# A change to a kernel

A Trainium2 kernel in raw Bass. Each change is traced through the code before it is run; then its result is given, and at the end why.

## The inputs

From the reference program:

~~~python
D_MODEL = 2048
BATCH = 1
SEQ = 256
DEPTH = 1
CHUNK = 64
HEAD_DIM = 64
N_HEADS_SWA = 16
N_KV_SWA = 4
N_HEADS_FOX = 16
WINDOW = 128
WINDOW_CHUNKS = WINDOW // CHUNK
Q_BLOCK = 128
ROPE_THETA = 10000.0
D_FF = 5632
CONV_W = 3
EPS = 1e-5
NEG_INF = -1e30
MIX_WIDTH = (N_HEADS_SWA + N_HEADS_FOX) * HEAD_DIM
SWA_Q = N_HEADS_SWA * HEAD_DIM
SWA_KV = N_KV_SWA * HEAD_DIM
FOX_W = N_HEADS_FOX * HEAD_DIM
IN_SPLITS = (SWA_Q, SWA_KV, SWA_KV, FOX_W, FOX_W, FOX_W, N_HEADS_FOX)
IN_WIDTH = SWA_Q + 2 * SWA_KV + 3 * FOX_W + N_HEADS_FOX
kernel_name = "hymba_swa_sink_fox_convffn"
_drawn_inputs = setup_inputs
def setup_inputs(seed: int = 0) -> dict:
    key = jax.random.key(seed)
    ks = jax.random.split(key, 14)
    f32 = jnp.float32
    x = jax.random.normal(ks[0], (BATCH, SEQ, D_MODEL), f32)
    norm_mix = 1.0 + 0.02 * jax.random.normal(ks[1], (DEPTH, D_MODEL), f32)
    w_in = jax.random.normal(ks[2], (DEPTH, D_MODEL, IN_WIDTH), f32) * D_MODEL ** -0.5
    sinks = 0.5 * jax.random.normal(ks[3], (DEPTH, N_HEADS_SWA), f32)
    b_f = jax.random.uniform(ks[4], (DEPTH, N_HEADS_FOX), f32, 1.0, 5.0)
    w_o = jax.random.normal(ks[5], (DEPTH, MIX_WIDTH, D_MODEL), f32) * MIX_WIDTH ** -0.5
    norm_ffn = 1.0 + 0.02 * jax.random.normal(ks[6], (DEPTH, D_MODEL), f32)
    w_up = jax.random.normal(ks[7], (DEPTH, D_MODEL, 2 * D_FF), f32) * D_MODEL ** -0.5
    conv_w = jax.random.normal(ks[8], (DEPTH, CONV_W, 2 * D_FF), f32) * CONV_W ** -0.5
    conv_b = 0.01 * jax.random.normal(ks[9], (DEPTH, 2 * D_FF), f32)
    w_down = jax.random.normal(ks[10], (DEPTH, D_FF, D_MODEL), f32) * D_FF ** -0.5
    norm_final = 1.0 + 0.02 * jax.random.normal(ks[11], (D_MODEL,), f32)
    return {"x": x, "norm_mix": norm_mix, "w_in": w_in, "sinks": sinks, "b_f": b_f,
            "w_o": w_o, "norm_ffn": norm_ffn, "w_up": w_up, "conv_w": conv_w,
            "conv_b": conv_b, "w_down": w_down, "norm_final": norm_final}
def setup_inputs(seed=0):
    import zlib
    import numpy as np
    out = dict(_drawn_inputs(seed))
    spreads = {}
    factors = {'norm_mix': 5.78, 'sinks': 8.0, 'norm_ffn': 3.85, 'conv_b': 8.0, 'norm_final': 2.909}
    for name, (base, spread) in spreads.items():
        noise = np.random.default_rng([zlib.crc32(name.encode()), seed]).standard_normal(out[name].shape)
        drawn = base * np.exp(spread * noise) if base else spread * noise
        out[name] = __import__('jax').numpy.asarray(drawn.astype(out[name].dtype))
    for name, factor in factors.items():
        out[name] = (out[name] * factor).astype(out[name].dtype)
    return out
~~~

## The kernel

This version passes the check below. Parts that the changes do not touch are left out, as marked.

~~~python
import numpy as np
import concourse.bass as bass
from concourse import mybir
from contextlib import ExitStack
F32 = mybir.dt.float32
R32 = mybir.dt.float32r
ALU = mybir.AluOpType
ACT = mybir.ActivationFunctionType
AX = mybir.AxisListType
P = 128
D = 2048
S = 256
KB = D // P
MT = S // P
HD = 64
NKV = 4
NH = 16
F = 5632
FB = F // P
EPS = 1e-5
QSCALE = HD ** -0.5
COL_QA, COL_KA, COL_VA = 0, 1024, 1280
COL_QF, COL_KF, COL_VF, COL_F = 1536, 2560, 3584, 4608
RING = 4
WARM = 9
LEAD = 3
TILE = 1024
VA_COLS = 256 + NH
SLOT = 4 * VA_COLS
QUADS = 4
UP_STEPS = FB // 2
QUAD_STEPS = 13
UP_DVE_STEPS = 4
GROUPS = D // 512
DOWN_TILES = FB // 2
T_KA = 4
T_QUAD = 8
QUAD_TILES = 16
T_WOA = T_QUAD + QUADS * QUAD_TILES
WOA_UNITS = 3
T_WOB = T_WOA + 4 * WOA_UNITS
WO_UNITS = 8
T_UP = T_WOB + 4 * (WO_UNITS - WOA_UNITS)
UP_TILES = 8
T_DOWN = T_UP + UP_STEPS * UP_TILES
HALF = 768
T_END = T_DOWN + GROUPS * DOWN_TILES
WOA_ORDER = [(u, kt) for kt in (0, 2, 1, 3) for u in range(WOA_UNITS)]
SLOTS_LOOP = {0: ["S0"], 2: ["S1"], 3: ["T0"], 4: ["V0", "S2"], 5: ["T1"], 6: ["V1", "S3"], 7: ["T2"],
              8: ["V2"], 9: ["T3"], 10: ["V3"]}
SLOTS_TAIL = {0: ["S0"], 1: ["S1"], 2: ["S2"], 3: ["T0", "S3"], 4: ["V0", "T1"], 5: ["V1", "T2"],
              6: ["V2", "T3"], 7: ["V3"]}
BIAS_SLOTS = [4, 5, 6, 8, 9, 10, 12, 13]
def at_slot(slots, s, kind):
    return [int(e[1]) for e in slots.get(s, []) if e[0] == kind]
class Steps:
    def __init__(self, eng, sem):
        self.eng, self.sem, self.base, self.k, self.i, self.per = eng, sem, 0, 0, 0, 0
    def loop(self, i, first, per):
        self.base, self.k = self.base + self.k - first * per, 0
        self.i, self.per = i, per
    def end(self, passes_end):
        assert self.k == self.per, f"steps per pass: {self.k}"
        self.base, self.k, self.i, self.per = self.base + passes_end * self.per, 0, 0, 0
    def done(self, ins):
        ins.then_inc(self.sem, 1)
        self.k += 1
    def wait(self):
        self.eng.wait_ge(self.sem, self.i * self.per + (self.base + self.k))
class Sbuf:
    def __init__(self, nc):
        self.nc, self.cursor = nc, (nc.sbuf_base + 63) // 64 * 64
# ... lines 73 to 76 left out
def program(nc, x, norm_mix, w_in, sinks, b_f, w_o, norm_ffn, w_up, conv_w, conv_b, w_down, norm_final,
            ident_c, tri_c, mask_a_c, mask_b_c, cos_c, sin_c, out):
    ctx = ExitStack()
    with ctx:
        sbuf = Sbuf(nc)
        sb = sbuf.place
        def ps(name, shape):
            return ctx.enter_context(nc.psum_tensor(name, shape, F32))
        def sem(name):
            return ctx.enter_context(nc.semaphore(name))
# ... lines 87 to 93 left out
        ident = sb("ident", [P, P])
        ones = sb("ones", [P, P])
        cst = sb("cst", [P, 384])
# ... lines 97 to 115 left out
        cos_r = sb("cos_r", [P, S])
        sin_r = sb("sin_r", [P, S])
        swap = sb("swap", [P, 2, S])
        rope_a = sb("rope_a", [P, 2, S])
        r1b = sb("r1b", [P, S])
        mask_a = sb("mask_a", [P, 384])
        mask_b = sb("mask_b", [P, 384])
        fg = sb("fg", [P, 8, MT, NH])
        nlf_hi = sb("nlf_hi", [P, MT, NH], R32)
        nlf_lo = sb("nlf_lo", [P, MT, NH], R32)
        ident_r = sb("ident_r", [NH, NH], R32)
        nft_hi = sb("nft_hi", [NH, S], R32)
        nft_lo = sb("nft_lo", [NH, S], R32)
        fcum = sb("fcum", [P, MT, NH])
        fq = sb("fq", [P, MT, 4])
        nsink = sb("nsink", [P, MT, NH])
        nsq = sb("nsq", [P, MT, 4])
        stat = sb("stat", [P, 4, 5, 4])
        bf_b = sb("bf_b", [P, NH])
# ... lines 135 to 142 left out
        key_bias = sb("key_bias", [P, NH, 384])
# ... lines 144 to 160 left out
        sc_ps = ps("sc_ps", [P, 2, 512])
        tr_ps = ps("tr_ps", [P, 2, 512])
        pv_ps = ps("pv_ps", [P, 512])
        x_banks = [acc[0][:], acc[2][:], acc[1][:], sc_ps[:, 0], sc_ps[:, 1], tr_ps[:, 0], tr_ps[:, 1], pv_ps[:]]
        d_w = [sem(f"d_w{i}") for i in range(RING)]
        d_x = [sem(f"d_x{i}") for i in range(4)]
        d_id, d_nrm, d_cnv, d_cst, d_gf, d_out = (sem(n) for n in (
            "d_id", "d_nrm", "d_cnv", "d_cst", "d_gf", "d_out"))
        hi_done, lo_done, mm_done = sem("hi_done"), sem("lo_done"), sem("mm_done")
        act_step, dve_step, pool_step = sem("act_step"), sem("dve_step"), sem("pool_step")
        cst_t, cst_c = sem("cst_t"), sem("cst_c")
        x_t, xhi, xlo = sem("x_t"), sem("xhi"), sem("xlo")
        evac_d, evac_a = sem("evac_d"), sem("evac_a")
        ones_s = sem("ones_s")
        rms1_root, rms1_done, diag_done, rms1_ps, r1b_done = (sem(n) for n in (
            "rms1_root", "rms1_done", "diag_done", "rms1_ps", "r1b_done"))
        f_abs, f_ln, nlf_s, fcum_ps, fcum_s, nft_ps, nft_hi_s, nft_lo_s, bias_ps, bias_s = (sem(n) for n in (
            "f_abs", "f_ln", "nlf_s", "fcum_ps", "fcum_s", "nft_ps", "nft_hi_s", "nft_lo_s",
            "bias_ps", "bias_s"))
        tri_s, kta_s, swap_s, krope_s, nsink_s, quad_s = (sem(n) for n in (
            "tri_s", "kta_s", "swap_s", "krope_s", "nsink_s", "quad_s"))
        scores_s, read_s, negmax_s, exp_s, prob_s, pt_ps, pt_s, pv_s, mixhi_s, mixlo_s = (sem(n) for n in (
            "scores_s", "read_s", "negmax_s", "exp_s", "prob_s", "pt_ps", "pt_s", "pv_s", "mixhi_s", "mixlo_s"))
        xcols_s, xt_ps, xts_s, yt_s, ysq_s, yhi_s, ylo_s, yt_ps, ynat_s, ysum_s, y2_ps, y2_root, r2_s = (sem(n) for n in (
            "xcols_s", "xt_ps", "xts_s", "yt_s", "ysq_s", "yhi_s", "ylo_s", "yt_ps", "ynat_s", "ysum_s", "y2_ps",
            "y2_root", "r2_s"))
        pad_s, u_s, c0_s, conv_s, silu_s, gated_s, ghi_s, glo_s = (sem(n) for n in (
            "pad_s", "u_s", "c0_s", "conv_s", "silu_s", "gated_s", "ghi_s", "glo_s"))
        z_s, zsq_s, z_tot, z_root, z_rms, fin_a, fin_d = (sem(n) for n in (
            "z_s", "zsq_s", "z_tot", "z_root", "z_rms", "fin_a", "fin_d"))
        win = w_in[0].rearrange("(t c p) n -> t p c n", p=P, c=4)
        wo = w_o[0].rearrange("(t c p) n -> t p c n", p=P, c=4)
        wup = w_up[0].rearrange("(t c p) n -> t p c n", p=P, c=4)
        wdn = w_down[0].rearrange("(t c p) n -> t p c n", p=P, c=2)
        def narrow(t, slot):
            return t[:, slot, 0:TILE].rearrange("p (c n) -> p c n", c=4)
        def wide(t, slot):
            return t[:, slot, 0:TILE].rearrange("p (c n) -> p c n", c=2)
        def with_gates(t, slot):
            return t[:, slot].rearrange("p (c n) -> p c n", c=4)
        flat = prob[:].rearrange("p a b n -> p (a b n)")
        rows = flat[:, D:D + 5 * P].rearrange("p (j n) -> p j n", j=5)
# ... lines 203 to 212 left out
        def tap(j, b, n=1):
            return cst[:, bass.ds(32 + 88 * j + b, n)]
        block = ctx.enter_context(nc.Block())
        @block.sync
        def _(sp):
            sp.dma_start(rows[0:KB, 0], norm_mix.rearrange("a (b p) -> (a b) p", p=P)).then_inc(d_nrm, 16)
            for c in range(4):
                for m in range(MT):
                    sp.dma_start(nat[:, m, c * 512:(c + 1) * 512],
                                 x[0, m * P:(m + 1) * P, c * 512:(c + 1) * 512]).then_inc(d_x[c], 16)
                sp.dma_start(with_gates(raw, c)[:, :, 0:256], win[c][:, :, COL_VA:COL_VA + 256]).then_inc(d_w[c], 16)
                sp.dma_start(with_gates(raw, c)[:, :, 256:VA_COLS], win[c][:, :, COL_F:COL_F + NH]).then_inc(d_w[c], 16)
            def load(t, slot, dst, src):
                sp.wait_ge(lo_done, t - (RING - 1))
                sp.dma_start(dst, src).then_inc(d_w[slot], 16)
            def load_unit(t, w, col, kts=range(4)):
                for k, kt in enumerate(kts):
# ... lines 230 to 253 left out
        def _(pool):
            pool.memset(ones[:], 1.0).then_inc(ones_s, 1)
            for j in range(3):
                pool.dma_start(rows[0:2 * FB, 1 + j], conv_w[0, j].rearrange("(b p) -> b p", p=P)).then_inc(d_cnv, 16)
            pool.dma_start(rows[0:2 * FB, 4], conv_b.rearrange("a (b p) -> (a b) p", p=P)).then_inc(d_cnv, 16)
            for dst, src in ((cos_t[:], cos_c), (sin_t[:], sin_c), (tri_f[:], tri_c), (mask_a[:], mask_a_c),
                             (mask_b[:], mask_b_c), (nsink[:, 0], sinks[0].partition_broadcast(P)),
                             (nsink[:, 1], sinks[0].partition_broadcast(P)), (bf_b[:], b_f[0].partition_broadcast(P))):
                pool.dma_start(dst, src).then_inc(d_cst, 16)
            for c in range(4):
                pool.wait_ge(d_x[c], 32)
            pool.wait_ge(kta_s, 4)
            pool.wait_ge(evac_a, 1)
            pool.wait_ge(nlf_s, 2)
            pool.wait_ge(fcum_s, 1)
            pool.wait_ge(nsink_s, 1)
            with pool.Fori(0, QUADS) as j:
                pool.wait_ge(mixlo_s, j * 4 + 1)
                pool.tensor_copy(kq[:], kta[:, bass.ds(j, 1), :].rearrange("p a n -> p (a n)"))
                pool.tensor_copy(vq[:], va[:, :, bass.ds(j * HD, HD)])
                pool.tensor_copy(fq[:], fcum[:, :, bass.ds(j * 4, 4)])
                pool.tensor_copy(nsq[:], nsink[:, :, bass.ds(j * 4, 4)]).then_inc(quad_s, 1)
            pool.wait_ge(read_s, 4 * QUADS + 1)
            pool.tensor_copy(xcols[:], nat[:, :, 0:2 * P]).then_inc(xcols_s, 1)
            with pool.Fori(1, WO_UNITS) as u:
                pool.wait_ge(xt_ps, u)
                pool.tensor_copy(xcols[:], nat[:, :, bass.ds(u * 2 * P, 2 * P)]).then_inc(xcols_s, 1)
            pool.wait_ge(mm_done, T_DOWN)
            pool.dma_start(gfin[:], norm_final.partition_broadcast(P)).then_inc(d_gf, 16)
        @block.scalar
        def _(act):
            act.dma_start(ident[:], ident_c).then_inc(d_id, 16)
            act.dma_start(rows[KB:2 * KB, 0], norm_ffn.rearrange("a (b p) -> (a b) p", p=P)).then_inc(d_nrm, 16)
            st = Steps(act, act_step)
            def split_hi(t, slot):
                act.wait_ge(d_w[slot], (t - slot) * (16 // RING) + 32)
                if not (isinstance(t, int) and t < RING):
                    act.wait_ge(mm_done, t - (RING - 1))
                n = SLOT if isinstance(t, int) and t < T_KA else TILE
                act.activation(hi[:, slot, 0:n], raw[:, slot, 0:n], ACT.Copy).then_inc(hi_done, 1)
            act.wait_ge(cst_t, 1)
            act.activation(cst[:, 0:2 * KB], pv_ps[:, 0:2 * KB], ACT.Copy).then_inc(cst_c, 1)
            act.wait_ge(cst_c, 1)
            split_hi(0, 0)
            for c in range(KB):
                act.wait_ge(x_t, c // 2 + 1)
                act.activation(act_hi[:, c], x_banks[c // 2][:, (c % 2) * S:(c % 2 + 1) * S], ACT.Copy,
                               scale=g1[:, c:c + 1]).then_inc(xhi, 1)
                if c in (7, 11):
                    split_hi(c // 4, c // 4)
            def rope_swap(bank, scale):
                for o in range(0, P, 32):
                    i = o ^ 32
                    ins = act.activation(swap[o:o + 32].rearrange("p a n -> p (a n)"), bank[i:i + 32, :], ACT.Copy, scale=scale)
                ins.then_inc(swap_s, 1)
            def values(bank, dst):
                act.activation(dst[:, 0], bank[:, 0:S], ACT.Copy, scale=r1c[:, 0:1])
                act.activation(dst[:, 1], bank[:, S:2 * S], ACT.Copy, scale=r1c[:, 1:2]).then_inc(evac_a, 1)
            split_hi(3, 3)
            act.wait_ge(d_x[3], 32)
# ... lines 314 to 322 left out
            for s in range(4):
# ... lines 324 to 330 left out
                if s == 1:
                    act.wait_ge(f_abs, 1)
                    st.done(act.activation(fg[:, 2], fg[:, 1], ACT.Exp, scale=-1.0))
                    st.wait()
                    act.activation(fg[:, 3], fg[:, 2], ACT.Ln, bias=1.0).then_inc(f_ln, 1)
                if s == 2:
                    act.wait_ge(rms1_ps, 1)
                    act.activation(r1b[:], sc_ps[:, 0, 0:S], ACT.Copy).then_inc(r1b_done, 1)
                if s == 3:
                    act.wait_ge(mm_done, T_KA + 4)
                    rope_swap(acc[1], 1.0)
                    act.wait_ge(fcum_ps, 1)
                    act.activation(fcum[:].rearrange("p a n -> p (a n)"), pv_ps[:, 0:MT * NH], ACT.Copy,
                                   scale=-1.0).then_inc(fcum_s, 1)
                    act.wait_ge(cst_t, 2)
                    act.activation(cst[:, 2 * KB:384], pv_ps[:, 128:480], ACT.Copy).then_inc(cst_c, 1)
                    act.wait_ge(krope_s, 1)
                    for h in range(2):
                        for e in range(2):
                            act.activation(kta[h * 64:h * 64 + 64, e::2, :], rope_b[e * 64:e * 64 + 64],
                                           ACT.Copy).then_inc(kta_s, 1)
            def attention(s, slots, q):
                for p in at_slot(slots, s - 1, "S"):
                    act.wait_ge(negmax_s, q * 4 + (p + 1))
                    for t in range(2):
                        for h in range(2):
                            pr = prob[:, p, h, 0:128] if t == 0 else prob[:, p, h, 128:384]
                            ins = act.activation(pr, pr, ACT.Exp, bias=stat[:, p, 0, 2 * t + h:2 * t + h + 1],
                                                 accum_out=stat[:, p, 1, 2 * t + h:2 * t + h + 1])
                    if p < 2:
                        ins = act.activation(stat[:, p, 3], stat[:, p, 2], ACT.Exp)
                    ins.then_inc(exp_s, 1)
                for e in slots.get(s, []):
                    p = int(e[1])
                    if e[0] == "T":
                        act.wait_ge(pt_ps, q * 4 + (p + 1))
                        act.activation(prob_t[:, p % 2], tr_ps[:, :, 0:384], ACT.Copy).then_inc(pt_s, 1)
                    if e[0] == "V":
                        act.wait_ge(pv_s, q * 4 + (p + 1))
                        chunk = q * 2 + (p if p < 2 else 8 + p - 2)
                        act.activation(mix_hi[:, bass.ds(chunk, 1), :].rearrange("p a n -> p (a n)"), pv_ps[:, 0:S],
                                       ACT.Copy).then_inc(mixhi_s, 1)
            def quad(j, attend):
                for s in range(QUAD_TILES):
                    split_hi(j * QUAD_TILES + (T_QUAD + s + LEAD), (s + LEAD) % RING)
                    if s == 4:
                        act.wait_ge(mm_done, j * QUAD_TILES + (T_QUAD + 4))
                        act.wait_ge(krope_s, j + 1)
                        rope_swap(acc[0], QSCALE)
                    if s == 15:
                        act.wait_ge(mm_done, j * QUAD_TILES + (T_QUAD + 16))
                        values(acc[1], vf)
                    if attend:
                        attention(s, SLOTS_LOOP, j - 1)
                    elif s == 1:
                        act.wait_ge(nft_ps, 1)
                        act.activation(nft_hi[:], sc_ps[0:NH, 1, 0:S], ACT.Copy).then_inc(nft_hi_s, 1)
                        act.activation(ident_r[:], ident[0:NH, 0:NH], ACT.Copy).then_inc(nft_hi_s, 1)
            quad(0, False)
            with act.Fori(1, QUADS) as j:
                quad(j, True)
            def take_xt(u):
                act.wait_ge(xt_ps, u + 1)
                if not (isinstance(u, int) and u == 0):
                    act.wait_ge(yt_s, u)
                act.activation(xts[:].rearrange("p a n -> p (a n)"), sc_ps[:, 0], ACT.Copy).then_inc(xts_s, 1)
            def after_y(u, par):
                act.wait_ge(yt_s, u + 1)
# ... lines 399 to 401 left out
                for b in range(2):
                    act.activation(act_hi[:, bass.ds(u * 2 + b, 1), :].rearrange("p a n -> p (a n)"), yt[:, par, b],
                                   ACT.Copy, scale=cst[:, bass.ds(u * 2 + (KB + b), 1)]).then_inc(yhi_s, 1)
            def take_ynat(u):
                act.wait_ge(yt_ps, u + 1)
                act.activation(nat[:, :, bass.ds(u * 256, 256)], sc_ps[:, 1].rearrange("p (m n) -> p m n", m=2),
                               ACT.Copy).then_inc(ynat_s, 1)
            for s in range(4 * WOA_UNITS):
                split_hi(T_WOA + s + LEAD, (s + LEAD) % RING)
# ... lines 411 to 431 left out
            def up_step(i, first):
                for s in range(UP_TILES):
# ... lines 434 to 436 left out
                    if first and s == 1:
                        act.wait_ge(y2_ps, 1)
                        act.activation(ysq[:, 0], pv_ps[:, 0:S], ACT.Sqrt, bias=eps, scale=1.0 / D).then_inc(y2_root, 1)
                    if s in (3, 7):
                        v = s // 4
# ... lines 442 to 450 left out
                    if s == 7:
                        for b in range(2):
                            act.wait_ge(gated_s, i * 2 + (b + 1))
                            act.activation(g_hi[:, bass.ds(i * 2 + b, 1), :].rearrange("p a n -> p (a n)"), silu[:, b],
                                           ACT.Copy).then_inc(ghi_s, 1)
            up_step(0, True)
            with act.Fori(1, UP_STEPS) as i:
# ... lines 458 to 478 left out
            for h in range(2):
                act.wait_ge(fin_d, 2 * h + 1)
                c0, c1 = (0, 2 * HALF) if h == 0 else (2 * HALF, D)
                act.dma_start(out[0, P:2 * P, c0:c1], nat[:, 1, c0:c1]).then_inc(d_out, 16)
        @block.vector
        def _(dve):
            st = Steps(dve, dve_step)
            def split_lo(t, slot):
                dve.wait_ge(hi_done, t + 1)
                n = SLOT if isinstance(t, int) and t < T_KA else TILE
                dve.tensor_tensor(lo[:, slot, 0:n], raw[:, slot, 0:n], hi[:, slot, 0:n].bitcast(F32),
                                  ALU.subtract).then_inc(lo_done, 1)
            dve.memset(small[:, 90:91], 0.0).then_inc(read_s, 1)
            dve.memset(small[:, 91:92], 0.0).then_inc(mixlo_s, 1)
            dve.memset(small[:, 92:93], 0.0).then_inc(z_s, 4)
            dve.memset(eps, EPS).then_inc(pad_s, 1)
            dve.wait_ge(cst_c, 1)
            split_lo(0, 0)
            for c in range(KB):
                dve.wait_ge(xhi, c // 2 * 2 + 2)
                dve.scalar_tensor_tensor(act_lo[:, c], x_banks[c // 2][:, (c % 2) * S:(c % 2 + 1) * S], g1[:, c:c + 1],
                                         act_hi[:, c].bitcast(F32), ALU.mult, ALU.subtract).then_inc(xlo, 1)
                if c in (7, 11):
                    split_lo(c // 4, c // 4)
            split_lo(3, 3)
            dve.wait_ge(d_cst, 128)
            dve.tensor_scalar(nsink[:], nsink[:], -1.0, None, ALU.mult).then_inc(nsink_s, 1)
            dve.tensor_copy(tri[:], tri_f[:]).then_inc(tri_s, 1)
            split_lo(4, 0)
            split_lo(5, 1)
# ... lines 509 to 512 left out
            for m in range(MT):
                dve.tensor_scalar(diag[:, m], ident[:], r1c[:, m:m + 1], None, ALU.mult).then_inc(diag_done, 1)
            split_lo(6, 2)
            def rope(bank, scale, tmp):
                dve.scalar_tensor_tensor(tmp[:], bank[:].rearrange("p (a n) -> p a n", a=2), scale,
                                         cos_r[:].unsqueeze(1).broadcast_to([P, 2, S]), ALU.mult, ALU.mult).then_inc(evac_d, 1)
            def rope_rest(dst, tmp):
                st.done(dve.tensor_tensor(swap[:], swap[:], sin_r[:].unsqueeze(1).broadcast_to([P, 2, S]), ALU.mult))
                st.wait()
                return dve.tensor_tensor(dst[:], tmp[:], swap[:], ALU.add)
            for s in range(4):
                split_lo(T_KA + s + LEAD, (s + LEAD) % RING)
                if s == 1:
# ... lines 526 to 529 left out
                    st.wait()
                    dve.scalar_tensor_tensor(fg[:, 1], fg[:, 0], -1.0, fg[:, 0], ALU.mult, ALU.max).then_inc(f_abs, 1)
                    st.done(dve.tensor_scalar(fg[:, 4], fg[:, 0], 0.0, None, ALU.min))
                    dve.wait_ge(f_ln, 1)
                    st.wait()
                    st.done(dve.tensor_tensor(fg[:, 5], fg[:, 3], fg[:, 4], ALU.subtract))
                    st.wait()
                    dve.tensor_copy(nlf_hi[:], fg[:, 5]).then_inc(nlf_s, 1)
                    dve.wait_ge(nlf_s, 1)
                    dve.tensor_tensor(nlf_lo[:], fg[:, 5], nlf_hi[:].bitcast(F32), ALU.subtract).then_inc(nlf_s, 1)
                if s == 2:
                    dve.wait_ge(r1b_done, 1)
# ... lines 542 to 550 left out
            def attention(s, slots, q):
                for p in at_slot(slots, s - 1, "S"):
                    dve.wait_ge(exp_s, q * 4 + (p + 1))
                    if p < 2:
                        st.done(dve.tensor_tensor(stat[:, p, 1], stat[:, p, 1], stat[:, p, 3], ALU.add))
                        st.wait()
                    st.done(dve.reciprocal(stat[:, p, 4], stat[:, p, 1]))
                    st.wait()
                    for t in range(2):
                        for h in range(2):
                            pr = prob[:, p, h, 0:128] if t == 0 else prob[:, p, h, 128:384]
                            ins = dve.tensor_scalar(pr, pr, stat[:, p, 4, 2 * t + h:2 * t + h + 1], None, ALU.mult)
                    ins.then_inc(prob_s, 1)
                for e in slots.get(s, []):
                    p = int(e[1])
                    if e[0] == "S":
                        dve.wait_ge(scores_s, q * 4 + (p + 1))
                        if p < 2:
                            ins = dve.tensor_tensor(prob[:, p], sc_ps[:, :, 0:384],
                                                    mask_a[:].unsqueeze(1).broadcast_to([P, 2, 384]), ALU.add)
                        else:
                            bias = key_bias[:, bass.ds(q * 4, 4), :]
                            for t in range(2):
                                for h in range(2):
                                    c0, c1 = (0, 128) if t == 0 else (128, 384)
                                    i = (p - 2) * 2 + h
                                    ins = dve.scalar_tensor_tensor(prob[:, p, h, c0:c1], sc_ps[:, h, c0:c1],
                                                                   fq[:, t, i:i + 1], bias[:, i, c0:c1], ALU.add, ALU.add)
                        ins.then_inc(read_s, 1)
                        dve.wait_ge(read_s, q * 4 + (p + 2))
                        for t in range(2):
                            c0, c1 = (0, 128) if t == 0 else (128, 384)
                            ins = dve.tensor_reduce(stat[:, p, 0, 2 * t:2 * t + 2], prob[:, p, :, c0:c1], AX.X, ALU.max,
                                                    negate=True)
                            if p < 2:
                                st.done(ins)
                        if p < 2:
                            st.wait()
                            nsv = nsq[:, :, 2 * p:2 * p + 2]
                            mv = stat[:, p, 0].rearrange("p (t h) -> p t h", t=2)
                            st.done(dve.tensor_tensor(mv, mv, nsv, ALU.min))
                            st.wait()
                            ins = dve.tensor_tensor(stat[:, p, 2].rearrange("p (t h) -> p t h", t=2), mv, nsv, ALU.subtract)
                        ins.then_inc(negmax_s, 1)
                    if e[0] == "V":
                        dve.wait_ge(mixhi_s, q * 4 + (p + 1))
                        chunk = q * 2 + (p if p < 2 else 8 + p - 2)
                        mh = mix_hi[:, bass.ds(chunk, 1), :].rearrange("p a n -> p (a n)").bitcast(F32)
                        dve.tensor_tensor(mix_lo[:, bass.ds(chunk, 1), :].rearrange("p a n -> p (a n)"), pv_ps[:, 0:S], mh,
                                          ALU.subtract).then_inc(mixlo_s, 1)
            def quad(j, attend):
                for s in range(QUAD_TILES):
                    split_lo(j * QUAD_TILES + (T_QUAD + s + LEAD), (s + LEAD) % RING)
                    if s == 5:
                        dve.wait_ge(mm_done, j * QUAD_TILES + (T_QUAD + 4))
                        dve.wait_ge(swap_s, j + 2)
                        rope(acc[0], QSCALE, rope_a)
                    if s == 9:
                        dve.wait_ge(evac_d, j * 3 + 2)
                        rope_rest(qa, rope_a).then_inc(krope_s, 1)
                    if s in (8, 12):
                        dve.wait_ge(mm_done, j * QUAD_TILES + (T_QUAD + s))
                        bank, dst, scale = (acc[1], kf, 1.0) if s == 8 else (acc[0], qf, QSCALE)
                        dve.scalar_tensor_tensor(dst[:], bank[:].rearrange("p (a n) -> p a n", a=2), scale,
                                                 r1b[:].unsqueeze(1).broadcast_to([P, 2, S]), ALU.mult,
                                                 ALU.mult).then_inc(evac_d, 1)
                    if attend:
                        if s == 0:
                            dve.wait_ge(quad_s, j)
                        attention(s, SLOTS_LOOP, j - 1)
                    elif s == 1:
                        dve.wait_ge(nft_hi_s, 1)
                        dve.tensor_tensor(nft_lo[:], sc_ps[0:NH, 1, 0:S], nft_hi[:].bitcast(F32),
                                          ALU.subtract).then_inc(nft_lo_s, 1)
                    elif s in BIAS_SLOTS:
                        n = BIAS_SLOTS.index(s)
                        if n == 0:
                            dve.wait_ge(kta_s, 4)
                        dve.wait_ge(bias_ps, n + 1)
                        rows2 = tr_ps[:, n % 2].rearrange("p (h k) -> p h k", h=2)
                        for c0, c1 in ((0, 128), (128, 384)):
                            ins = dve.tensor_tensor(key_bias[:, 2 * n:2 * n + 2, c0:c1], rows2[:, :, 0:c1 - c0],
                                                    mask_b[:, c0:c1].unsqueeze(1).broadcast_to([P, 2, c1 - c0]), ALU.add)
                        ins.then_inc(bias_s, 1)
            quad(0, False)
            with dve.Fori(1, QUADS) as j:
                st.loop(j, 1, QUAD_STEPS)
                quad(j, True)
                st.end(QUADS)
            def make_y(u, par, bank):
# ... lines 641 to 643 left out
                dve.tensor_tensor(yt[:, par].rearrange("p a n -> p (a n)"), bank[:], xts[:].rearrange("p a n -> p (a n)"),
                                  ALU.add).then_inc(yt_s, 1)
                dve.wait_ge(yt_s, u + 1)
                dve.wait_ge(ysq_s, u + 1)
                if not (isinstance(u, int) and u == 0):
                    dve.wait_ge(ysum_s, u)
                dve.tensor_tensor(ysum[:], ysum[:], ysq[:], ALU.add).then_inc(ysum_s, 1)
                for b in range(2):
                    dve.wait_ge(yhi_s, u * 2 + (b + 1))
# ... lines 653 to 749 left out
            dve.wait_ge(zsq_s, GROUPS)
            dve.tensor_reduce(tot3, ss3, AX.X, ALU.add).then_inc(z_tot, 1)
            dve.wait_ge(z_root, 1)
            dve.reciprocal(r3, root3).then_inc(z_rms, 1)
# ... lines 754 to 759 left out
        def _(pe):
# ... lines 761 to 764 left out
            pe.wait_ge(d_nrm, 32)
            pe.transpose(pv_ps[:, 0:2 * KB], rows[0:2 * KB, 0, :], ident[0:2 * KB, 0:2 * KB]).then_inc(cst_t, 1)
            def turn_x_pair(pr):
                pe.wait_ge(d_x[pr // 2], 32)
                if pr == 7:
                    pe.wait_ge(cst_c, 1)
                for b in range(2):
                    for m in range(MT):
                        o = b * S + m * P
                        c = 2 * pr + b
                        ins = pe.transpose(x_banks[pr][:, o:o + P], nat[:, m, c * P:(c + 1) * P], ident[:])
                ins.then_inc(x_t, 1)
            for pr in range(4):
                turn_x_pair(pr)
            def mm3(dst, a_hi, a_lo, b_hi, b_lo, start=False):
                pe.matmul(dst, a_hi, b_hi, start=start, stop=False, skip_group_check=True)
                pe.matmul(dst, a_hi, b_lo, start=False, stop=False, skip_group_check=True)
                return pe.matmul(dst, a_lo, b_hi, start=False, stop=True, skip_group_check=True)
            def features(t, slot, bank, kt, a_hi, a_lo, first):
                pe.wait_ge(lo_done, t + 1)
                wh, wl = narrow(hi, slot), narrow(lo, slot)
                for c in range(4):
                    for b in range(2):
                        ins = mm3(bank[:, b * S:(b + 1) * S], wh[:, c, b * P:(b + 1) * P], wl[:, c, b * P:(b + 1) * P],
                                  a_hi[:, 4 * kt + c], a_lo[:, 4 * kt + c], start=first and c == 0 and b == 0)
                ins.then_inc(mm_done, 1)
# ... lines 791 to 800 left out
            for kt in range(4):
                pe.wait_ge(lo_done, kt + 1)
                wh, wl = with_gates(hi, kt), with_gates(lo, kt)
                for c in range(4):
                    k = 4 * kt + c
                    pe.wait_ge(xlo, k + 1 if k else 4)
                    for m, bank in enumerate((acc[0], acc[2])):
                        ins = mm3(bank[:, 0:VA_COLS], act_hi[:, k, m * P:(m + 1) * P],
                                  act_lo[:, k, m * P:(m + 1) * P], wh[:, c], wl[:, c], start=k == 0)
                    if kt < 2 and c == 1:
                        turn_x_pair(2 * kt + 4)
                        turn_x_pair(2 * kt + 5)
                ins.then_inc(mm_done, 1)
            for kt in range(4):
                features(T_KA + kt, kt, acc[1], kt, act_hi, act_lo, kt == 0)
                if kt == 2:
                    pe.wait_ge(ones_s, 1)
                    pe.wait_ge(diag_done, 2)
                    for m in range(MT):
                        ins = pe.matmul(sc_ps[:, 0, m * P:(m + 1) * P], ones[:], diag[:, m], start=True, stop=True)
                    ins.then_inc(rms1_ps, 1)
                if kt == 3:
                    pe.wait_ge(nlf_s, 2)
                    pe.wait_ge(tri_s, 1)
                    for m in range(MT):
                        for k in range(m + 1):
                            t0 = 0 if k == m else P
                            for n, part in enumerate((nlf_hi, nlf_lo)):
                                ins = pe.matmul(pv_ps[:, m * NH:(m + 1) * NH], tri[:, t0:t0 + P], part[:, k],
                                                start=m == 0 and k == 0 and n == 0, stop=True, skip_group_check=True)
                    ins.then_inc(fcum_ps, 1)
                if kt == 3:
                    pe.wait_ge(d_cnv, 64)
                    pe.wait_ge(fcum_s, 1)
                    for j in range(4):
                        ins = pe.transpose(pv_ps[:, 128 + 88 * j:216 + 88 * j], rows[0:88, 1 + j, :], ident[0:88, 0:88])
                    ins.then_inc(cst_t, 1)
            def attention(s, slots, q):
                for e in slots.get(s, []):
                    p = int(e[1])
                    if e[0] == "S":
                        if p == 0:
                            pe.wait_ge(quad_s, q + 1)
                            pe.wait_ge(evac_a, q + 2)
                            pe.wait_ge(evac_d, q * 3 + 4)
                        pe.wait_ge(read_s, q * 4 + (p + 1))
                        for c0, c1, qs, n in ((0, 128, 0, 128), (128, 384, 128, 256)):
                            for h in range(2):
                                half = slice(h * HD, (h + 1) * HD)
                                qv, kv = (qa[half, p], kq[half]) if p < 2 else (qf[half, p - 2], kf[half, p - 2])
                                ins = pe.matmul(sc_ps[:, h, c0:c1], qv[:, qs:qs + 128], kv[:, 0:n], start=c0 == 0,
                                                stop=True, skip_group_check=True)
                        ins.then_inc(scores_s, 1)
                    if e[0] == "T":
                        pe.wait_ge(prob_s, q * 4 + (p + 1))
                        for h in range(2):
                            for c in range(3):
                                ins = pe.transpose(tr_ps[:, h, c * P:(c + 1) * P], prob[:, p, h, c * P:(c + 1) * P], ident[:])
                        ins.then_inc(pt_ps, 1)
                    if e[0] == "V":
                        pe.wait_ge(pt_s, q * 4 + (p + 1))
                        pe.wait_ge(mixlo_s, q * 4 + (p + 1))
                        for h in range(2):
                            i = (p - 2) * 2 + h
                            v = vq[:] if p < 2 else vf[:, :, i * HD:(i + 1) * HD]
                            half = slice(h * HD, (h + 1) * HD)
                            pe.matmul(pv_ps[half, 0:S], v[:, 0], prob_t[:, p % 2, h, 0:S], start=True, stop=False,
                                      skip_group_check=True)
                            ins = pe.matmul(pv_ps[half, P:S], v[:, 1], prob_t[:, p % 2, h, S:384], start=False, stop=True,
                                            skip_group_check=True)
                        ins.then_inc(pv_s, 1)
            def quad(j, attend):
                for s in range(QUAD_TILES):
                    n, kt = divmod(s, 4)
                    if kt == 0:
                        if n == 0:
                            if attend:
                                pe.wait_ge(evac_d, j * 3 + 1)
                            else:
                                pe.wait_ge(evac_a, 1)
                        if n == 1:
                            if attend:
                                pe.wait_ge(evac_a, j + 1)
                            else:
                                pe.wait_ge(swap_s, 1)
                                pe.wait_ge(evac_d, 1)
                        if n == 2:
                            pe.wait_ge(swap_s, j + 2)
                            pe.wait_ge(evac_d, j * 3 + 2)
                        if n == 3:
                            pe.wait_ge(evac_d, j * 3 + 3)
                    t = j * QUAD_TILES + (T_QUAD + s)
                    if n < 3:
                        features(t, kt, acc[n % 2], kt, act_hi, act_lo, kt == 0)
                    else:
                        tokens(t, kt, acc[1], kt, kt == 0)
                    if attend:
                        attention(s, SLOTS_LOOP, j - 1)
                    elif s == 1:
                        for n, c0, c1 in ((0, 0, S), (1, P, S)):
                            ins = pe.matmul(sc_ps[0:NH, 1, c0:c1], fg[:, 5, n], tri_f[:, 0:c1 - c0], start=n == 0,
                                            stop=n == 1, skip_group_check=True)
                        ins.then_inc(nft_ps, 1)
                    elif s in BIAS_SLOTS:
                        n = BIAS_SLOTS.index(s)
                        if n == 0:
                            pe.wait_ge(nft_lo_s, 1)
                            pe.wait_ge(nft_hi_s, 2)
                        if n > 1:
                            pe.wait_ge(bias_s, n - 1)
                        for h in range(2):
                            pick = ident_r[:, 2 * n + h:2 * n + h + 1].broadcast_to([NH, P])
                            pe.matmul(tr_ps[:, n % 2, h * S:(h + 1) * S], pick, nft_hi[:], start=h == 0, stop=False,
                                      skip_group_check=True)
                            ins = pe.matmul(tr_ps[:, n % 2, h * S:(h + 1) * S], pick, nft_lo[:], start=False, stop=True,
                                            skip_group_check=True)
                        ins.then_inc(bias_ps, 1)
            quad(0, False)
            with pe.Fori(1, QUADS) as j:
                quad(j, True)
            def turn_x(u):
                pe.wait_ge(xcols_s, u + 1)
                for b in range(2):
# ... lines 924 to 1004 left out
def constants():
# ... lines 1006 to 1010 left out
    q, k = np.arange(P)[:, None], np.arange(S)[None, :]
    def mask(valid):
        both = np.concatenate([valid(q, k[:, :P]), valid(q + P, k)], axis=1)
        return np.where(both, 0.0, -1e30).astype(np.float32)
    return {
        "ident_c": np.eye(P, dtype=np.float32),
        "tri_c": np.concatenate([tri, np.ones((P, P), np.float32)], axis=1),
        "mask_a_c": mask(lambda q, k: (q // 64 - k // 64 >= 0) & (q // 64 - k // 64 <= 1)),
        "mask_b_c": mask(lambda q, k: k <= q),
        "cos_c": np.concatenate([cos] * 4),
        "sin_c": np.concatenate([-sin, sin] * 2),
    }
NAMES = ("x", "norm_mix", "w_in", "sinks", "b_f", "w_o", "norm_ffn", "w_up", "conv_w", "conv_b", "w_down", "norm_final")
def kernel(**inputs):
    import concourse.bacc as bacc
# ... lines 1026 to 1029 left out
    args = [nc.dram_tensor(name, a.shape, mybir.dt.from_np(a.dtype), kind="ExternalInput").ap()
            for name, a in arrays.items()]
    result = nc.dram_tensor("result", (1, S, D), F32, kind="ExternalOutput").ap()
# ... lines 1033 to 1035 left out
~~~

## The check

Each version is built for the chip and then run in the instruction-level simulator with its race detector on. The run must end, and the outputs must be finite and agree with the reference within bounds. A version can fail by a data race, a semaphore race, a deadlock, NaN or inf, wrong values, a read of memory that it has not written, or a refusal by the build. The simulator fills memory that was never written with NaN and refuses most reads of bytes that still belong to an earlier tile. The race detector takes semaphore waits and drains, with what follows from them, as order. Queue order serves between TensorE's matmuls and transposes, except in the row-tile case below; on another engine it does not order a compute instruction's write after an earlier compute instruction's read, whatever the distance. It also counts as data races, when nothing orders them, two engines on one PSUM bank and 32-partition quadrant, reads included; two matmuls from different row tiles of one tiling mode into one bank and quadrant; and two Pool instructions in which different Q7 cores both read or both write the same 16 partitions, the cores being counted from each operand's start partition. A wait on an engine's compute instruction covers its earlier compute instructions. Most reads of SBUF or PSUM bytes last written under another tensor's name are refused, padding included.

## Change 1, to the kernel above

~~~diff
--- before.py
+++ after.py
@@ -50,7 +50,8 @@
               8: ["V2"], 9: ["T3"], 10: ["V3"]}
 SLOTS_TAIL = {0: ["S0"], 1: ["S1"], 2: ["S2"], 3: ["T0", "S3"], 4: ["V0", "T1"], 5: ["V1", "T2"],
               6: ["V2", "T3"], 7: ["V3"]}
-BIAS_SLOTS = [4, 5, 6, 8, 9, 10, 12, 13]
+X_THEN = [3, 11, 15]
+BIAS_SLOTS = [7, 10, 11, 13]
 def at_slot(slots, s, kind):
     return [int(e[1]) for e in slots.get(s, []) if e[0] == kind]
 class Steps:
@@ -119,13 +120,11 @@
         rope_a = sb("rope_a", [P, 2, S])
         r1b = sb("r1b", [P, S])
         mask_a = sb("mask_a", [P, 384])
-        mask_b = sb("mask_b", [P, 384])
+        mask_b = sb("mask_b", [P, P])
         fg = sb("fg", [P, 8, MT, NH])
         nlf_hi = sb("nlf_hi", [P, MT, NH], R32)
         nlf_lo = sb("nlf_lo", [P, MT, NH], R32)
-        ident_r = sb("ident_r", [NH, NH], R32)
-        nft_hi = sb("nft_hi", [NH, S], R32)
-        nft_lo = sb("nft_lo", [NH, S], R32)
+        nft = sb("nft", [NH, S])
         fcum = sb("fcum", [P, MT, NH])
         fq = sb("fq", [P, MT, 4])
         nsink = sb("nsink", [P, MT, NH])
@@ -174,9 +173,9 @@
         ones_s = sem("ones_s")
         rms1_root, rms1_done, diag_done, rms1_ps, r1b_done = (sem(n) for n in (
             "rms1_root", "rms1_done", "diag_done", "rms1_ps", "r1b_done"))
-        f_abs, f_ln, nlf_s, fcum_ps, fcum_s, nft_ps, nft_hi_s, nft_lo_s, bias_ps, bias_s = (sem(n) for n in (
-            "f_abs", "f_ln", "nlf_s", "fcum_ps", "fcum_s", "nft_ps", "nft_hi_s", "nft_lo_s",
-            "bias_ps", "bias_s"))
+        f_abs, f_ln, nlf_s, fcum_ps, fcum_s, nft_ps, nft_s, nft_out, d_bias, bias_s = (sem(n) for n in (
+            "f_abs", "f_ln", "nlf_s", "fcum_ps", "fcum_s", "nft_ps", "nft_s", "nft_out",
+            "d_bias", "bias_s"))
         tri_s, kta_s, swap_s, krope_s, nsink_s, quad_s = (sem(n) for n in (
             "tri_s", "kta_s", "swap_s", "krope_s", "nsink_s", "quad_s"))
         scores_s, read_s, negmax_s, exp_s, prob_s, pt_ps, pt_s, pv_s, mixhi_s, mixlo_s = (sem(n) for n in (
@@ -188,6 +187,7 @@
             "pad_s", "u_s", "c0_s", "conv_s", "silu_s", "gated_s", "ghi_s", "glo_s"))
         z_s, zsq_s, z_tot, z_root, z_rms, fin_a, fin_d = (sem(n) for n in (
             "z_s", "zsq_s", "z_tot", "z_root", "z_rms", "fin_a", "fin_d"))
+        nft_dram = nc.dram_tensor("nft_dram", (NH, S), F32).ap()
         win = w_in[0].rearrange("(t c p) n -> t p c n", p=P, c=4)
         wo = w_o[0].rearrange("(t c p) n -> t p c n", p=P, c=4)
         wup = w_up[0].rearrange("(t c p) n -> t p c n", p=P, c=4)
@@ -216,10 +216,17 @@
         @block.sync
         def _(sp):
             sp.dma_start(rows[0:KB, 0], norm_mix.rearrange("a (b p) -> (a b) p", p=P)).then_inc(d_nrm, 16)
-            for c in range(4):
+            def load_x(c):
                 for m in range(MT):
                     sp.dma_start(nat[:, m, c * 512:(c + 1) * 512],
                                  x[0, m * P:(m + 1) * P, c * 512:(c + 1) * 512]).then_inc(d_x[c], 16)
+            load_x(0)
+            for c in range(4):
+                if c == 0:
+                    load_x(1)
+                if c == 1:
+                    load_x(2)
+                    load_x(3)
                 sp.dma_start(with_gates(raw, c)[:, :, 0:256], win[c][:, :, COL_VA:COL_VA + 256]).then_inc(d_w[c], 16)
                 sp.dma_start(with_gates(raw, c)[:, :, 256:VA_COLS], win[c][:, :, COL_F:COL_F + NH]).then_inc(d_w[c], 16)
             def load(t, slot, dst, src):
@@ -267,6 +274,12 @@
             pool.wait_ge(nlf_s, 2)
             pool.wait_ge(fcum_s, 1)
             pool.wait_ge(nsink_s, 1)
+            pool.wait_ge(nft_s, 1)
+            pool.dma_start(nft_dram, nft[:]).then_inc(nft_out, 16)
+            pool.wait_ge(nft_out, 16)
+            for n in range(4):
+                pool.dma_start(key_bias[:, 4 * n:4 * n + 4, P:384],
+                               nft_dram[4 * n:4 * n + 4].partition_broadcast(P)).then_inc(d_bias, 16)
             with pool.Fori(0, QUADS) as j:
                 pool.wait_ge(mixlo_s, j * 4 + 1)
                 pool.tensor_copy(kq[:], kta[:, bass.ds(j, 1), :].rearrange("p a n -> p (a n)"))
@@ -294,13 +307,12 @@
             act.wait_ge(cst_t, 1)
             act.activation(cst[:, 0:2 * KB], pv_ps[:, 0:2 * KB], ACT.Copy).then_inc(cst_c, 1)
             act.wait_ge(cst_c, 1)
-            split_hi(0, 0)
             for c in range(KB):
                 act.wait_ge(x_t, c // 2 + 1)
                 act.activation(act_hi[:, c], x_banks[c // 2][:, (c % 2) * S:(c % 2 + 1) * S], ACT.Copy,
                                scale=g1[:, c:c + 1]).then_inc(xhi, 1)
-                if c in (7, 11):
-                    split_hi(c // 4, c // 4)
+                if c in X_THEN:
+                    split_hi(X_THEN.index(c), X_THEN.index(c))
             def rope_swap(bank, scale):
                 for o in range(0, P, 32):
                     i = o ^ 32
@@ -342,8 +354,6 @@
                     act.wait_ge(fcum_ps, 1)
                     act.activation(fcum[:].rearrange("p a n -> p (a n)"), pv_ps[:, 0:MT * NH], ACT.Copy,
                                    scale=-1.0).then_inc(fcum_s, 1)
-                    act.wait_ge(cst_t, 2)
-                    act.activation(cst[:, 2 * KB:384], pv_ps[:, 128:480], ACT.Copy).then_inc(cst_c, 1)
                     act.wait_ge(krope_s, 1)
                     for h in range(2):
                         for e in range(2):
@@ -384,8 +394,9 @@
                         attention(s, SLOTS_LOOP, j - 1)
                     elif s == 1:
                         act.wait_ge(nft_ps, 1)
-                        act.activation(nft_hi[:], sc_ps[0:NH, 1, 0:S], ACT.Copy).then_inc(nft_hi_s, 1)
-                        act.activation(ident_r[:], ident[0:NH, 0:NH], ACT.Copy).then_inc(nft_hi_s, 1)
+                        act.activation(nft[:], sc_ps[0:NH, 1, 0:S], ACT.Copy).then_inc(nft_s, 1)
+                        act.wait_ge(cst_t, 2)
+                        act.activation(cst[:, 2 * KB:384], pv_ps[:, 128:480], ACT.Copy).then_inc(cst_c, 1)
             quad(0, False)
             with act.Fori(1, QUADS) as j:
                 quad(j, True)
@@ -493,13 +504,12 @@
             dve.memset(small[:, 92:93], 0.0).then_inc(z_s, 4)
             dve.memset(eps, EPS).then_inc(pad_s, 1)
             dve.wait_ge(cst_c, 1)
-            split_lo(0, 0)
             for c in range(KB):
                 dve.wait_ge(xhi, c // 2 * 2 + 2)
                 dve.scalar_tensor_tensor(act_lo[:, c], x_banks[c // 2][:, (c % 2) * S:(c % 2 + 1) * S], g1[:, c:c + 1],
                                          act_hi[:, c].bitcast(F32), ALU.mult, ALU.subtract).then_inc(xlo, 1)
-                if c in (7, 11):
-                    split_lo(c // 4, c // 4)
+                if c in X_THEN:
+                    split_lo(X_THEN.index(c), X_THEN.index(c))
             split_lo(3, 3)
             dve.wait_ge(d_cst, 128)
             dve.tensor_scalar(nsink[:], nsink[:], -1.0, None, ALU.mult).then_inc(nsink_s, 1)
@@ -569,6 +579,7 @@
                             ins = dve.tensor_tensor(prob[:, p], sc_ps[:, :, 0:384],
                                                     mask_a[:].unsqueeze(1).broadcast_to([P, 2, 384]), ALU.add)
                         else:
+                            dve.wait_ge(bias_s, 4)
                             bias = key_bias[:, bass.ds(q * 4, 4), :]
                             for t in range(2):
                                 for h in range(2):
@@ -618,20 +629,13 @@
                         if s == 0:
                             dve.wait_ge(quad_s, j)
                         attention(s, SLOTS_LOOP, j - 1)
-                    elif s == 1:
-                        dve.wait_ge(nft_hi_s, 1)
-                        dve.tensor_tensor(nft_lo[:], sc_ps[0:NH, 1, 0:S], nft_hi[:].bitcast(F32),
-                                          ALU.subtract).then_inc(nft_lo_s, 1)
                     elif s in BIAS_SLOTS:
                         n = BIAS_SLOTS.index(s)
-                        if n == 0:
-                            dve.wait_ge(kta_s, 4)
-                        dve.wait_ge(bias_ps, n + 1)
-                        rows2 = tr_ps[:, n % 2].rearrange("p (h k) -> p h k", h=2)
-                        for c0, c1 in ((0, 128), (128, 384)):
-                            ins = dve.tensor_tensor(key_bias[:, 2 * n:2 * n + 2, c0:c1], rows2[:, :, 0:c1 - c0],
-                                                    mask_b[:, c0:c1].unsqueeze(1).broadcast_to([P, 2, c1 - c0]), ALU.add)
-                        ins.then_inc(bias_s, 1)
+                        dve.wait_ge(d_bias, 16 * n + 16)
+                        kb = key_bias[:, 4 * n:4 * n + 4, :]
+                        mask = mask_b[:].unsqueeze(1).broadcast_to([P, 4, P])
+                        dve.tensor_tensor(kb[:, :, 0:P], kb[:, :, P:2 * P], mask, ALU.add)
+                        dve.tensor_tensor(kb[:, :, 2 * P:384], kb[:, :, 2 * P:384], mask, ALU.add).then_inc(bias_s, 1)
             quad(0, False)
             with dve.Fori(1, QUADS) as j:
                 st.loop(j, 1, QUAD_STEPS)
@@ -807,10 +811,10 @@
                     for m, bank in enumerate((acc[0], acc[2])):
                         ins = mm3(bank[:, 0:VA_COLS], act_hi[:, k, m * P:(m + 1) * P],
                                   act_lo[:, k, m * P:(m + 1) * P], wh[:, c], wl[:, c], start=k == 0)
-                    if kt < 2 and c == 1:
-                        turn_x_pair(2 * kt + 4)
-                        turn_x_pair(2 * kt + 5)
                 ins.then_inc(mm_done, 1)
+                if kt == 0:
+                    for pr in range(4, 8):
+                        turn_x_pair(pr)
             for kt in range(4):
                 features(T_KA + kt, kt, acc[1], kt, act_hi, act_lo, kt == 0)
                 if kt == 2:
@@ -829,12 +833,6 @@
                                 ins = pe.matmul(pv_ps[:, m * NH:(m + 1) * NH], tri[:, t0:t0 + P], part[:, k],
                                                 start=m == 0 and k == 0 and n == 0, stop=True, skip_group_check=True)
                     ins.then_inc(fcum_ps, 1)
-                if kt == 3:
-                    pe.wait_ge(d_cnv, 64)
-                    pe.wait_ge(fcum_s, 1)
-                    for j in range(4):
-                        ins = pe.transpose(pv_ps[:, 128 + 88 * j:216 + 88 * j], rows[0:88, 1 + j, :], ident[0:88, 0:88])
-                    ins.then_inc(cst_t, 1)
             def attention(s, slots, q):
                 for e in slots.get(s, []):
                     p = int(e[1])
@@ -901,20 +899,11 @@
                             ins = pe.matmul(sc_ps[0:NH, 1, c0:c1], fg[:, 5, n], tri_f[:, 0:c1 - c0], start=n == 0,
                                             stop=n == 1, skip_group_check=True)
                         ins.then_inc(nft_ps, 1)
-                    elif s in BIAS_SLOTS:
-                        n = BIAS_SLOTS.index(s)
-                        if n == 0:
-                            pe.wait_ge(nft_lo_s, 1)
-                            pe.wait_ge(nft_hi_s, 2)
-                        if n > 1:
-                            pe.wait_ge(bias_s, n - 1)
-                        for h in range(2):
-                            pick = ident_r[:, 2 * n + h:2 * n + h + 1].broadcast_to([NH, P])
-                            pe.matmul(tr_ps[:, n % 2, h * S:(h + 1) * S], pick, nft_hi[:], start=h == 0, stop=False,
-                                      skip_group_check=True)
-                            ins = pe.matmul(tr_ps[:, n % 2, h * S:(h + 1) * S], pick, nft_lo[:], start=False, stop=True,
-                                            skip_group_check=True)
-                        ins.then_inc(bias_ps, 1)
+                        pe.wait_ge(d_cnv, 64)
+                        pe.wait_ge(fcum_s, 1)
+                        for j in range(4):
+                            ins = pe.transpose(pv_ps[:, 128 + 88 * j:216 + 88 * j], rows[0:88, 1 + j, :], ident[0:88, 0:88])
+                        ins.then_inc(cst_t, 1)
             quad(0, False)
             with pe.Fori(1, QUADS) as j:
                 quad(j, True)
@@ -1016,7 +1005,7 @@
         "ident_c": np.eye(P, dtype=np.float32),
         "tri_c": np.concatenate([tri, np.ones((P, P), np.float32)], axis=1),
         "mask_a_c": mask(lambda q, k: (q // 64 - k // 64 >= 0) & (q // 64 - k // 64 <= 1)),
-        "mask_b_c": mask(lambda q, k: k <= q),
+        "mask_b_c": mask(lambda q, k: k <= q)[:, :P].copy(),
         "cos_c": np.concatenate([cos] * 4),
         "sin_c": np.concatenate([-sin, sin] * 2),
     }
~~~

### Trace

1. Hunks in order.
- `X_THEN = [3, 11, 15]` is new; `BIAS_SLOTS` becomes `[7, 10, 11, 13]`.
- `mask_b` shrinks to [P, P]; `nft` [NH, S] F32 replaces `ident_r`, `nft_hi` and `nft_lo`.
- Semaphores `nft_s`, `nft_out` and `d_bias` replace `nft_hi_s`, `nft_lo_s` and `bias_ps`.
- `nft_dram` (NH, S) is a new DRAM tensor.
- SP: the loads of x are issued in another order against the first weight loads.
- Pool: one DMA stores `nft`, then four DMAs load `key_bias[..., P:384]`, all counted on `d_bias`.
- ACT, DVE: splits 0, 1, 2 follow x blocks 3, 11, 15; the copy of `cst[:, 2*KB:384]` moves to quad 0, s 1; ACT writes `nft`.
- DVE: `wait_ge(bias_s, 4)` before Fox scores; the key bias is built from SBUF.
- PE: x pairs 4 to 7 follow tile 0; the convolution transposes move to quad 0, s 1; the bias matmuls go.
- The constant `mask_b_c` is cut to 128 columns.

2. Start of the pipeline: can the moved splits deadlock? PE turns pairs 0 to 3, so `x_t` reaches 4. ACT at c=3 needs `x_t` 2, then runs `split_hi(0, 0)`, which needs `d_w[0]` 32. DVE at c=3 needs `xhi` 4, then `hi_done` 1, giving `lo_done` 1. PE tile 0 needs `lo_done` 1 and `xlo` 4 for k=0..3, all reached. PE then turns pairs 4 to 7. ACT at c=11 needs `x_t` 6 and splits tile 1; at c=15 it needs `x_t` 8 and splits tile 2. PE tile 1 needs `lo_done` 2 and `xlo` 5 to 8; tile 2 needs `lo_done` 3. `split_hi(3, 3)` and `split_lo(3, 3)` follow. The chain moves forward throughout, and the order of `hi_done` remains 0, 1, 2, 3.

3. Banks in that part. Pairs 0 to 7 use acc0, acc2, acc1, sc0, sc1, tr0, tr1, pv. Tile 0 writes acc0 and acc2 after `pe.wait_ge(xlo, 4)`, when DVE has read c=0..3 and, through `xhi`, ACT too. Pair 7 writes `pv_ps` after `cst_c` 1, when the norm columns have been read. In each pair DVE waits `c // 2 * 2 + 2`, so ACT has finished both halves. No bank has two engines at once.

4. SP order. `load_x(0)`, `load_x(1)`, w0, `load_x(2)`, `load_x(3)`, w1, w2, w3. Each `d_x[c]` gets two increments of 16 and is awaited at 32; each `d_w[c]` is first awaited at 32. These are full totals, so which DMA lands first does not matter. Later, `load` for t=4 is issued after `lo_done` 1, so `d_w[0]` 48 has one outstanding DMA.

5. Convolution transposes. PE in quad 0, s 1 waits `d_cnv` 64 and `fcum_s` 1, then writes `pv_ps[:, 128:480]`. ACT waits `cst_t` 2 and copies it. `rows` lies in `prob`; does any DVE score write come before the reads? DVE writes `prob` only after `scores_s`, which PE increments later in its queue. The next `pv_ps` write is "V" at quad 1, s 4, after `pt_s`, an ACT instruction later than the copy. Waits on `cst_c` 2 may stand in omitted lines; the printed ones do not show them. PE and ACT meet without a cycle: ACT waits `nft_ps`, then `cst_t`, and PE needs only the earlier `fcum_s`.

6. `nft`. The PE matmuls fill `sc_ps[0:NH, 1, 0:S]` and raise `nft_ps`; ACT copies 16 rows of 256 F32 to `nft` and raises `nft_s`. Pool waits for that, stores it, and waits `nft_out` 16 before reading `nft_dram`. One DMA with its full count: the DRAM bytes have landed. The next write of `sc_ps` bank 1 is behind `quad_s` 1, raised by Pool after `nft_s`, so the ACT read is ordered.

7. Values of the bias. `key_bias[:, i, 128:384]` holds the row for all 256 keys. DVE adds the triangular mask to columns 128:256 into 0:128 (query tile 0), leaves 128:256 without mask (queries 128 up, keys 0 to 127, all valid), and masks 256:384 in place. This equals the old sum with the [P, 384] mask, whose middle part is zero. The broadcast mask is [P, 4, P], matching `kb[:, :, 0:P]`. All operands are F32 in SBUF, legal for the Vector engine. `mask_b` is covered by `d_cst` 128.

8. Is overwriting `key_bias` by DMA ordered behind earlier users of those bytes? Its placement is partly left out. The old code had DVE wait `kta_s` 4; Pool waits `kta_s` 4 before the DMAs, and that follows `krope_s` from DVE. Printed lines show nothing later.

9. Now `d_bias`. The lines are `for n in range(4): pool.dma_start(key_bias[:, 4 * n:4 * n + 4, P:384], ...).then_inc(d_bias, 16)`, with no wait between them. All four can be in flight. DVE waits `16 * n + 16`: 16 at s 7, 32 at s 10, 48 at s 11, 64 at s 13. Does 16 mean that DMA 0 has landed? Each DMA posts its count as +1 from up to 16 engines that finish independently. The Trainium skill's DMA page ("Why a DMA increments its semaphore by 16") says that with two DMAs in flight on one semaphore, a wait on the running multiple can pass before the earlier DMA has fully landed, because increments of the later one fill the count. Ten from DMA 0 and six from DMA 1 meet 16.

10. Does sharing Pool's queue rescue it? The same page says completion is not ordered among engines, and that two DMAs through the same engine are not ordered for dependent data. Nothing between the issues is a wait, so the first three waits can be met by different sets of increments. Only `d_bias` 64, for n=3, is a total. The passing lines printed use totals (`d_x` 32, `d_cnv` 64, `d_cst` 128) or one DMA at a time (`d_w`), so none of them relies on this.

11. Consequence at n=0: DVE reads `key_bias[:, 0:4, 128:384]` while DMA 0 may still write. The unordered access is the data side of the same fault; the wait at 16 is where it is first met. Does anything else order DVE at s 7 behind the DMAs? `quad_s` 1 is awaited only in quad 1, and Pool raises it without waiting `d_bias`. Nothing does.

12. Remaining places. `dve.wait_ge(bias_s, 4)` on its own four increments is satisfied after s 13 of quad 0, before the first Fox score in quad 1. The removed `bias_ps` and `nft_hi_s` waits go with their increments. `tr_ps` next gets transposes in quad 1, behind `prob_s`, which follows the x reads of both engines.

13. Weighing. The re-ordered start, the moved transposes and the bias arithmetic hold. The fault is the partial waits 16, 32 and 48 on `d_bias` with four unordered DMAs counting on it, present on every schedule as a wait which different increments can meet. The data race behind it is the second reading. The forecast is a semaphore race, met when DVE first waits on `d_bias` in quad 0.

Verdict before the run: it fails with a semaphore race (chance of passing: 10 in 100).

### Result

The version deadlocked.

~~~text
DeadlockException: Deadlock detected!
simulate(): machine quiescent with 44 timeline(s) still parked — deadlock:
  core 0 I-2101: parked on SemWait { wait: SyncWait { sync_type: semaphore, id: 114, ant_name: Some("hi_done"), wait_mode: sem_ge_imm, wait_value: Some(15), wait_reg: None }, receive_overhead_ns: 7 }
  core 0 I-3492: parked on SemWait { wait: SyncWait { sync_type: semaphore, id: 115, ant_name: Some("lo_done"), wait_mode: sem_ge_imm, wait_value: Some(59), wait_reg: None }, receive_overhead_ns: 29 }
[cut]
~~~

## Trying a fix

The message, cut after two lines, parks one wait on `hi_done` 15 and another on `lo_done` 59. The first is DVE's `split_lo(14)`. The second is PE's: the moved `for j in range(4):` rebinds `quad`'s argument `j` to 3, so at s 2 `t` is 3*16 + 8 + 2 = 58, not 10, and `features` waits 59. `mm_done` stays at 10; ACT's `split_hi(14, 2)` needs 11, so neither `hi_done` nor `lo_done` can advance. The loop needs another variable. The deadlock hid the `d_bias` fault of steps 9 and 10: a later DMA's increments can fill DVE's partial waits. Pool must wait for each DMA's total before issuing the next; that keeps DVE's four waits as they stand.

~~~diff
--- before.py
+++ after.py
@@ -281,4 +281,5 @@
                 pool.dma_start(key_bias[:, 4 * n:4 * n + 4, P:384],
                                nft_dram[4 * n:4 * n + 4].partition_broadcast(P)).then_inc(d_bias, 16)
+                pool.wait_ge(d_bias, 16 * n + 16)
             with pool.Fori(0, QUADS) as j:
                 pool.wait_ge(mixlo_s, j * 4 + 1)
@@ -902,6 +903,6 @@
                         pe.wait_ge(d_cnv, 64)
                         pe.wait_ge(fcum_s, 1)
-                        for j in range(4):
-                            ins = pe.transpose(pv_ps[:, 128 + 88 * j:216 + 88 * j], rows[0:88, 1 + j, :], ident[0:88, 0:88])
+                        for i in range(4):
+                            ins = pe.transpose(pv_ps[:, 128 + 88 * i:216 + 88 * i], rows[0:88, 1 + i, :], ident[0:88, 0:88])
                         ins.then_inc(cst_t, 1)
             quad(0, False)
~~~

With `j` left at 0, PE at s 2 waits `lo_done` 11 and goes on to raise `mm_done` 11. Each later DMA's increments on `d_bias` now come after the full earlier count, so DVE's waits 16, 32, 48 and 64 each have one meaning. Pool's new waits depend only on its own DMAs and add no cycle. The remaining risk is a race over left-out lines, such as the placement of `key_bias` or a reader of `cst`; a pass is likelier. Chance of passing: 82 in 100.

The patched version passed the check.

The pass confirms the two hunks together; the patched version was not run on a chip, and no run tested the `d_bias` hunk alone. The loop's new name cures the deadlock. `pool.wait_ge(d_bias, 16 * n + 16)` cures the shared count but adds more order than needed: it gives up the overlap of the four DMAs and holds back `quad_s` 1. That Pool "must wait for each DMA's total before issuing the next" is too strict: a semaphore for each DMA, with DVE waiting for 16 on each, would serve as well. The wait at n=3 could go, since 64 is already a total.

## Why change 1 failed

A Python `for` loop binds its variable in the enclosing function, so later trips compute with the last value. Before the change the transposes' loop stood in the `kt` loop outside `quad`, where it could not touch that parameter. By the code, a chip would hang too (not run): the wait value is built into the instruction. For `d_bias`, an increment that a wait did not count must be ordered after that wait or after the increments it counted.

The trace in hindsight. Step 5 missed the fault. It followed the moved transposes through `fcum_s`, `nft_ps` and `cst_t` and said "PE and ACT meet without a cycle", which holds for those waits, but did not check the block's new scope, `def quad(j, attend):`. Recomputing `t` for s=2 by hand would have shown a wait far above the 14 that `lo_done` can reach there.

Step 12 took `bias_s` 4 as reached after s 13, though DVE parks at s=3. Step 13 held the moved transposes to be sound, which is false, and forecast a semaphore race where DVE first waits on `d_bias`; DVE does not get there. The reasoning of steps 9 and 10 on the shared count agrees with the Trainium skill's DMA page, but the failing run stopped too early to test it or to reach the read at s 7 in step 11, and the patched version orders those DMAs.

To carry over. When a block with its own loop moves into a kernel-building function, check whether its loop variable rebinds a parameter or counter that later code uses, and recompute the first wait value after the block.
